# A change to a kernel

A Trainium2 kernel in raw Bass. Each change is traced through the code before it is run; then its result is given, and at the end why.

## The inputs

From the reference program:

~~~python
D_MODEL = 1024
BATCH = 1
SEQ = 512
DEPTH = 1
CHUNK = 64
HEAD_DIM = 64
N_HEADS_FOX = 8
N_HEADS_CHUNK = 8
WIDTH_FOX = N_HEADS_FOX * HEAD_DIM
WIDTH_CHUNK = N_HEADS_CHUNK * HEAD_DIM
LEFT_CHUNKS = 8
BAND_CHUNKS = LEFT_CHUNKS + 1
REL_CLIP = 128
Q_BLOCK = 128
D_FF = 2816
CONV_WIDTH = 3
LN_EPS = 1e-5
N_MOD = 6
PROJ_SIZES = (WIDTH_FOX, WIDTH_FOX, WIDTH_FOX, N_HEADS_FOX,
              WIDTH_CHUNK, WIDTH_CHUNK, WIDTH_CHUNK, D_MODEL, D_MODEL)
PROJ_COLS = sum(PROJ_SIZES)
DEPTH_2 = 2
N_MIXERS = 2
N_META = 16
N_HEADS = 16
QK_NOPE_DIM = 64
QK_ROPE_DIM = 32
QK_HEAD_DIM = QK_NOPE_DIM + QK_ROPE_DIM
V_HEAD_DIM = 64
Q_LORA_RANK = 384
KV_LORA_RANK = 256
ROPE_THETA = 10000.0
POOL_WINDOWS = (2, 4, 8, 16)
N_POOL_GROUPS = len(POOL_WINDOWS)
POOL_GROUP_DIM = D_MODEL // N_POOL_GROUPS
NORM_EPS = 1e-6
N_MLA_LAYERS = len(range(0, DEPTH_2, N_MIXERS))
N_POOL_LAYERS = DEPTH_2 - N_MLA_LAYERS
_drawn_inputs = setup_inputs
def setup_inputs(seed=0):
    out = dict(first_inputs(seed))
    for name, value in second_inputs(seed + 1).items():
        if name != "x":
            out[name + "_2"] = value
    return out
def setup_inputs(seed=0):
    import zlib
    import numpy as np
    out = dict(_drawn_inputs(seed))
    spreads = {}
    factors = {'rel_bias': 2.98, 'conv_b': 5.038, 'b_ada': 2.886, 'ffn_conv_b_2': 5.217}
    for name, (base, spread) in spreads.items():
        noise = np.random.default_rng([zlib.crc32(name.encode()), seed]).standard_normal(out[name].shape)
        drawn = base * np.exp(spread * noise) if base else spread * noise
        out[name] = __import__('jax').numpy.asarray(drawn.astype(out[name].dtype))
    for name, factor in factors.items():
        out[name] = (out[name] * factor).astype(out[name].dtype)
    return out
~~~

## The kernel

This version passes the check below. Parts that the changes do not touch are left out, as marked.

~~~python
from contextlib import ExitStack
import concourse.bass as bass
from concourse import mybir
P = 128
D = 1024
KD = D // P
S1 = 512
META = 16
S2 = S1 + META
H1 = 8
H2 = 16
FF = 2816
KF = FF // P
QB = 128
RQ, RKV = 384, 256
NOPE, ROPE = 64, 32
POOLS = (2, 4, 8, 16)
ALPHA = 2.0 ** 0.25
LN_EPS, RMS_EPS = 1e-5, 1e-6
BLK = 1024
C_PAD = P - META
SHIFT = 16
RING = 4
# ... lines 24 to 29 left out
ds = bass.ds
# ... lines 31 to 37 left out
BLK0, _n = {}, 0
for _name, _b, _t in STAGES:
    BLK0[_name] = _n
# ... lines 41 to 43 left out
BATCH = {
    "forget": [(1, 0, 0)], "qk": [(4, 3, 0)], "v": [(4, 3, 0)],
    "merge": [(4, 3, 0), (4, 5, 0), (4, 9, 0), (4, 11, 0)],
    "out": [(4, 3, 0)], "up_a": [(4, 3, 0)], "down_a": [(4, 11, 0)], "dqkv": [(4, 3, 0), (2, 5, 0)],
    "uq": [(2, 0, 0), (2, 1, 2), (2, 2, 0), (2, 3, 2)], "uk": [(4, 0, 0), (4, 1, 0)],
    "uv": [(5, 0, 0), (5, 1, 0)], "wo": [(4, 3, 0)],
# ... lines 50 to 54 left out
TAILS = {"wo": (1, 4), "down_b": (1, 4), "pool": (0, 8), "down_c": (1, 4)}
TAIL_N = {name: j for j, name in enumerate(TAILS)}
TAIL0 = {name: sum(n for _, n in list(TAILS.values())[:j]) for name, j in TAIL_N.items()}
def tiles_in(name, k, before=None):
    return sum(1 for n, _, p in BATCH[name][:before] for j in range(n) if (p + j) % 4 == k)
# ... lines 60 to 65 left out
def free_before(name, batch, i, g=0):
# ... lines 67 to 72 left out
ATT = {"mla": (TILES2, KEYS2, S2, H2 // 2, 256)}
STG = {"mla": ("q", "k", "v")}
# ... lines 75 to 79 left out
COL2 = 248
# ... lines 81 to 98 left out
def program(nc, xT, meta, stream, ada, vecs, consts, rel, rope, yT):
    with ExitStack() as ctx:
        def sb(name, cols, dt=F32):
            return ctx.enter_context(nc.sbuf_tensor(name, [P, cols], dt))
        def region(*tensors):
            with ExitStack() as over:
                return [over.enter_context(nc.sbuf_tensor(n, [P, c], dt)) for n, c, dt in tensors]
        def sem(name):
            return ctx.enter_context(nc.semaphore(name))
        X = sb("X", KD * S2)
        (PT_hi, PT_lo) = region(("PT_hi", 2 * 4 * 256, F32R), ("PT_lo", 2 * 4 * 256, F32R))
        w_raw = sb("w_raw", RING * BLK)
        w_hi = sb("w_hi", RING * BLK, F32R)
        w_lo = sb("w_lo", RING * BLK, F32R)
        (work_r,) = region(("work_r", 4 * S2, F32R))
        work = sb("work", 4 * S2)
# ... lines 115 to 119 left out
        ones = sb("ones", P)
        ident_bf = sb("ident_bf", P, BF16)
        causal_bf = sb("causal_bf", P, BF16)
        chunk_bf = sb("chunk_bf", P, BF16)
        ident_r = sb("ident_r", P, F32R)
# ... lines 125 to 131 stand in the diff
        (_, QK, XC, ada_w, ada_acc) = region(
            ("shift", SHIFT, F32), ("QK", 16 * S1, F32), ("XC", KD * S2, F32), ("ada_w", 4 * D, F32),
            ("ada_acc", D, F32))
        (_, _, V_hi, V_lo, rel_raw, rel_hi, rel_lo, q_hi, q_lo, k_hi, k_lo, sel_bf, F_bf, F_tmp) = region(
# ... lines 136 to 139 left out
        (O_split, mg_hi, mg_lo, gate, acc) = region(
            ("O_split", SHIFT + 16 * S1, F32R), ("mg_hi", KD * S1, F32R), ("mg_lo", KD * S1, F32R),
            ("gate", 4 * S1, F32), ("acc", 4 * S1, F32))
        mid_hi, mid_lo = region(("mid_hi", KF * S2, F32R), ("mid_lo", KF * S2, F32R))
# ... lines 144 to 153 stand in the diff
        PS = ctx.enter_context(nc.psum_tensor("PS", [P, 4, 2 * 512], F32))
        w_in = [sem(f"w_in{i}") for i in range(RING)]
        w_hi_ok, w_lo_ok = sem("w_hi_ok"), sem("w_lo_ok")
        w_used = sem("w_used")
        full = sem("full")
        free = [sem(f"free{i}") for i in range(4)]
        x_in, cst_in, set_up, tab_in = sem("x_in"), sem("cst_in"), sem("set_up"), sem("tab_in")
        dve, act = sem("dve_step"), sem("act_step")
        ada_in = [sem(f"ada_in{i}") for i in range(4)]
        ada_used, ada_mm, cond_ok = sem("ada_used"), sem("ada_mm"), sem("cond_ok")
        n_mean, n_xc, n_sq, n_sq_used, n_ln, n_r0, n_rs = (
            sem(s) for s in ("n_mean", "n_xc", "n_sq", "n_sq_used", "n_ln", "n_r0", "n_rs"))
        sq4_ok, sum4_ok = sem("sq4_ok"), sem("sum4_ok")
        x4_ok = sem("x4_ok")
        xr_ok = sem("xr_ok")
        x_ok = sem("x_ok")
        t_ok, t_hi, h_ok = sem("t_ok"), sem("t_hi"), sem("h_ok")
# ... lines 171 to 177 stand in the diff
        rel_in, rel_ok, rh_ok, rl_ok = sem("rel_in"), sem("rel_ok"), sem("rh_ok"), sem("rl_ok")
        s1_full, nmax1_ok, p1_ok, pn1_ok = sem("s1_full"), sem("nmax1_ok"), sem("p1_ok"), sem("pn1_ok")
        pt1_full, pt1_hi, pt1_lo, pv1_done = sem("pt1_full"), sem("pt1_hi"), sem("pt1_lo"), sem("pv1_done")
        o1_hi, o1_lo = sem("o1_hi"), sem("o1_lo")
        stg_hi, stg_lo = sem("stg_hi"), sem("stg_lo")
        s_full, nmax_ok = sem("s_full"), sem("nmax_ok")
        p_ok, pn_ok = sem("p_ok"), sem("pn_ok")
        pt_full, pt_hi, pt_lo = sem("pt_full"), sem("pt_hi"), sem("pt_lo")
        pv_done = sem("pv_done")
        o_hi, o_lo = sem("o_hi"), sem("o_lo")
# ... lines 188 to 201 left out
        def ht(t, k, n=S1):
            return t[:, k * S2:k * S2 + n]
# ... lines 204 to 243 left out
        def v1(name, i):
            c = VEC[name]
            if isinstance(i, int):
                return vec[:, c + i:c + i + 1]
            return vec[:, ds(i + c, 1)]
        def wtile(t, slot, kk, m, cols=4):
# ... lines 250 to 253 left out
        def psum2(k):
            return PS[:, k, COL2:COL2 + S2]
        def psumT(k, T):
            return psum1(k) if T == S1 else psum2(k)
        def wait_tile(eng, name, bi, i, g=0):
            n, end, _ = BATCH[name][bi]
            if i == n - 1:
                eng.wait_ge(w_used, g * NB[name] + (BLK0[name] + end + 1 + RING))
            else:
                per = sum(x[0] - 1 for x in BATCH[name])
                own = sum(x[0] - 1 for x in BATCH[name][:bi])
                eng.wait_ge(full, g * per + (FULL0[name] + own + i + 1))
        def wait_out(eng, name, bi, i, g=0):
            eng.wait_ge(free[(BATCH[name][bi][2] + i) % 4], free_before(name, bi, i, g) + 2)
# ... lines 268 to 283 left out
        def out_sem(name, bi, i):
            return free[(BATCH[name][bi][2] + i) % 4]
        class Chain:
            def __init__(self, eng, s):
                self.eng, self.s, self.base, self.k, self.g, self.per = eng, s, 0, 0, None, 0
            def done(self, ins):
                ins.then_inc(self.s, 1)
                self.k += 1
            def wait(self, back=0):
                n = self.base + self.k - back
                self.eng.wait_ge(self.s, n if self.g is None else self.g * self.per + n)
# ... lines 295 to 299 left out
        def over_pairs(eng, pairs, U, step, chain=None, per=0):
# ... lines 301 to 314 left out
        def head_raw(name, p, par):
            if name == "q":
                return Q2[:, ds(p * (2 * S2) + par * S2, S2)]
            if name == "k":
                return K2[64 * par:64 * par + 64, ds(p * S2, S2)]
            return v_raw2[:, :].rearrange("p (t c) -> p t c", t=5)[:, :, ds(p * P + par * 64, 64)]
        def head_part(name, par, hi):
            if name in ("q", "k"):
                t = {("q", 1): q2_hi, ("q", 0): q2_lo, ("k", 1): k2_hi, ("k", 0): k2_lo}[name, hi]
                return t[0 if name == "q" else 64 * par:P if name == "q" else 64 * par + 64,
# ... lines 325 to 330 stand in the diff
        def k_raw1(p):
            o = (p // FOX1) * 8 + 4 + p % FOX1
            return QK[:, o * S1:(o + 1) * S1]
        def k_part1(t, p):
            return t[:, (p % 2) * S1:(p % 2 + 1) * S1]
        def rel_part1(t, p, par=None):
# ... lines 337 to 357 left out
        def _(sp):
# ... lines 359 to 410 left out
        def _(pe):
            cnt_ = {"sq": 0, "norm": 0}
            pe.sem_inc(w_used, RING)
            pe.sem_inc(pt_full, 2)
            pe.sem_inc(pv_done, 2)
            def spans(T):
                return [(0, S1, 0)] if T == S1 else [(0, HALF2, COL2), (HALF2, S2, COL2)]
            def mm3(out, w_h, w_l, x_h, x_l, cuts, start, stop):
                last = None
                for i, (w, x) in enumerate(((w_l, x_h), (w_h, x_l), (w_h, x_h))):
                    for a, b, c0 in cuts:
                        last = pe.matmul(out[:, c0 + a:c0 + b], w, x[:, a:b], start=start and i == 0,
                                         stop=stop and i == 2)
# ... lines 424 to 430 stand in the diff
                    kk = kks[bi_] if isinstance(kks, tuple) else kks
                    pe.wait_ge(w_lo_ok, n + (b + 1 + RING))
                    for m in range(tiles):
                        if bi_ == 0:
                            begin(name, bi, m, g)
                        for k in range(kk):
                            kt = done + k
                            if m == 0 and h_ready is not None:
                                pe.wait_ge(h_ready[0], h_ready[1] + kt + 1)
                            xh, xl = x(kt)
                            last = mm3(PS[:, m, :], wtile(w_hi, slot, k, m, cols), wtile(w_lo, slot, k, m, cols),
                                       xh, xl, spans(T), bi_ == 0 and k == 0,
                                       bi_ == len(blocks) - 1 and k == kk - 1)
                        if bi_ == len(blocks) - 1 and m < tiles - 1:
# ... lines 445 to 451 stand in the diff
                        if four and k == first:
                            pe.wait_ge(x4_ok, four)
                        elif ready is not None:
                            pe.wait_ge(ready[0], ready[1] + k + 1)
                        x = ht(m_out, 0) if four and k == first else src(k)
                        for a, b, c0 in spans(T):
# ... lines 458 to 472 stand in the diff
                return lambda k: (ht(H_hi, k, T), ht(H_lo, k, T))
            def attention1():
                def scores(n):
# ... lines 476 to 485 left out
                    for j, (l, r) in enumerate(((q_lo, kh), (q_hi, kl), (q_hi, kh))):
                        for par in range(2):
                            rows = slice(64 * par, 64 * par + 64)
                            pe.matmul(scores1(n, par)[:, 0:w], l[rows, qs], r[rows, 0:w], start=j == 0, stop=False,
                                      skip_group_check=True)
                    for par in range(2):
# ... lines 492 to 496 left out
                        else:
                            lo = 0 if i else P
# ... lines 499 to 551 left out
                tiles, keys, T, pairs, c0 = ATT["mla"]
# ... lines 553 to 758 left out
            def pool_half(s):
                for b in range(2):
                    n = BLK0["pool"] + b
                    slot = n % RING
# ... lines 763 to 788 left out
            def norm_after(nxt, n, T, ready, mean, src, four=0):
                for k in (0, 1):
                    pe.wait_ge(free[k], FREE0[nxt][k] + 1)
                norm(n, T, ready, mean, src, four)
            norm_after("up_a", KD, S1, (x_ok, 0), True, x1, 1)
            norm_after("up_a", KD, S1, (x_ok, 8), True, x1)
            ffn1("up_a", "down_a", S1, 8)
# ... lines 796 to 813 stand in the diff
                            last = mm3(PS[:, m, :], wtile(w_hi, slot, k, j, 2), wtile(w_lo, slot, k, j, 2),
                                       xh, xl, spans(S2), k == 0, k == 2)
                        last.then_inc(full if j == 0 else w_used, 1)
            pe.wait_ge(h_ok, 29)
            for b in range(2):
                slot = (BLK0["uk"] + b) % RING
                pe.wait_ge(w_lo_ok, BLK0["uk"] + b + 1 + RING)
# ... lines 821 to 829 left out
            for b in range(2):
                slot = (BLK0["uv"] + b) % RING
# ... lines 832 to 871 left out
            head("up_c", "pool", 1, KD + len(POOL_DVE))
            ffn2("up_c", "down_c", 2 * KF)
            sum_squares("down_c", 1)
# ... lines 875 to 881 stand in the diff
                gp.tensor_tensor(w_lo[:, o], w_raw[:, o], w_hi[:, o].bitcast(F32), ALU.subtract)\
                  .then_inc(w_lo_ok, 1)
            def lower_blocks(a, b):
                while a % RING and a < b:
                    lower(a, a % RING)
                    a += 1
                turns = (b - a) // RING
                if turns:
                    with gp.Fori(0, turns) as g:
                        for j in range(RING):
                            lower(g * RING + (a + j), j)
                for n in range(a + turns * RING, b):
                    lower(n, n % RING)
            def lower_heads1():
# ... lines 896 to 905 left out
                def lower_rel(p):
                    gp.wait_ge(rh_ok, p - FOX1 + 1)
                    gp.tensor_tensor(rel_part1(rel_lo, p), rel_raw[:, :], rel_part1(rel_hi, p).bitcast(F32),
                                     ALU.subtract).then_inc(rl_ok, 1)
                for p in range(PAIRS1):
                    lower_k(p)
                    lower_q(p, 0)
                    if p >= FOX1:
# ... lines 914 to 955 stand in the diff
                j = TAIL_N[name]
                for k in range(KD):
                    gp.wait_ge(wm_ok[s], j * KD + k + 1)
                    gp.tensor_tensor(hf(X, k, s), hf(X, k, s), hf(work, k % 2, s), ALU.add).then_inc(xh_ok[s], 1)
            gchain = Chain(gp, gp_step)
            def pooled_gp(s):
# ... lines 962 to 975 left out
                two, four = KD + POOL_SUM0[2], KD + POOL_SUM0[2] + 1
# ... lines 977 to 1019 left out
        def _(act_):
            cnt_ = {"sq": 0, "xc": 0, "ln": 0, "t": 0, "four": 0}
            chain = Chain(act_, act)
            act_.sem_inc(p_ok, 2)
            def log_and_exp():
                act_.preload_act_table_set("natural_log_exp_and_others")
            def copy(out, in_, scale=1.0):
                return act_.activation(out, in_, ACT.Copy, scale=scale)
            def upper(name, b, g=0):
                n = BLK0[name] + b
                slot = n % RING
# ... lines 1031 to 1038 stand in the diff
                    while b < end + RING:
                        upper(name, b, g)
                        b += 1
                    if take is not None:
                        take(bi)
                while b < NB[name] + RING:
                    upper(name, b, g)
                    b += 1
            def loop(name, turns, take=None, per=0):
                with act_.Fori(0, turns) as g:
                    chain.turn(g, per)
                    stage(name, g, None if take is None else lambda bi: take(g, bi))
                chain.end(turns)
            def norm(n, T, eps, src, ready, mean=False):
                if cnt_["t"]:
                    act_.wait_ge(h_ok, cnt_["t"])
                bufs = 4 if mean else 2
                for k in range(n):
                    if mean:
                        cnt_["xc"] += 1
                        act_.wait_ge(n_xc, cnt_["xc"])
                    else:
                        ready(k)
                    if k >= bufs:
                        act_.wait_ge(n_sq_used, cnt_["sq"] + 1 - bufs)
# ... lines 1064 to 1076 stand in the diff
                    act_.activation(x1(k), x1(k), ACT.Identity, bias=v1(bias, k), scale=v1(gain, k)).then_inc(x_ok, 1)
            def take_first(name):
                cnt_["four"] += 1
                def take(_):
                    for m in range(4):
                        wait_tile(act_, name, 0, m)
                        tile = ht(m_out, m, S2)
                        copy(tile, psum2(m)).then_inc(out_sem(name, 0, m), 1)
# ... lines 1085 to 1094 left out
            def take_half(name, s, tiles=range(4), scale=None):
                four = TAILS[name][1] == 4
# ... lines 1097 to 1127 left out
            def split(n, T, hi, scale=None, shift=None):
                for k in range(n):
                    cnt_["t"] += 1
                    act_.wait_ge(t_ok, cnt_["t"])
                    if scale is not None:
                        w = ht(work, k % 2, T)
                        chain.done(act_.activation(w, w, ACT.Identity, bias=mod[:, shift * 8 + k:shift * 8 + k + 1],
                                                   scale=modp[:, scale * 8 + k:scale * 8 + k + 1]))
                        chain.wait()
                    copy(hi(k), ht(work, k % 2, T)).then_inc(t_hi, 1)
# ... lines 1138 to 1156 left out
            def attention1():
                def exps(n, par):
# ... lines 1159 to 1162 left out
                    act_.activation(p_buf1(n, par), scores1(n, par)[:, 0:keys_to1(n)], ACT.Exp,
                                    bias=small[:, c:c + 1], accum_out=small[:, 4 + c:5 + c]).then_inc(p1_ok, 1)
# ... lines 1165 to 1194 left out
                            round_rel1(nxt)
                    if i == 1 and p:
                        take_out(p - 1)
# ... lines 1198 to 1213 stand in the diff
                    act_.wait_ge(pt_full, p * U + (t + 1))
                    act_.activation(ht(work, t % 2, S2)[0:qn, 0:ke], PS[0:qn, t % 2, c0:c0 + ke],
                                    ACT.Exp, bias=small[0:qn, t % 2:t % 2 + 1],
                                    accum_out=small[0:qn, 2 + t % 2:3 + t % 2]).then_inc(p_ok, 1)
                def weights(p, w):
                    par, i = divmod(w, nq)
                    q0, qn, _ = tiles[i]
                    act_.wait_ge(pt_full, p * U + (w + 3))
                    if i in (0, 2):
                        act_.wait_ge(pv_done, p * 4 + (2 * par + 1 + i // 2))
# ... lines 1224 to 1232 left out
                def step(p, t, first, last):
# ... lines 1234 to 1239 left out
                    if i < ns:
                        if par == 0:
                            stage_head(p, 1, i)
                        elif not last:
# ... lines 1244 to 1252 stand in the diff
            def ffn(up, down, T, layer, mid0):
                def take(g, _):
                    act_.wait_ge(midl_ok, g * 2 + (mid0 + 1))
                    for m in range(4):
                        wait_tile(act_, up, 0, m, g)
                        c = layer * 8 * KF + 4 * m
                        act_.activation(ht(work, m, T), psumT(m, T), ACT.Identity,
                                        bias=v1("conv", g * 16 + (c + 3)), scale=v1("conv", g * 16 + (c + 2)))\
# ... lines 1261 to 1300 left out
            def take_merge(g, bi):
                for m in range(4):
# ... lines 1303 to 1307 left out
                        wait_tile(act_, "merge", bi, m, g)
                        act_.activation(gate[:, m * S1:(m + 1) * S1], psum1(m), ACT.Sigmoid)\
                            .then_inc(out_sem("merge", bi, m), 1)
                    if bi == 3:
                        act_.wait_ge(a_ok, g * 4 + (4 + m + 1))
                        copy(mg_hi[:, ds((g * 4 + m) * S1, S1)], acc[:, m * S1:(m + 1) * S1]).then_inc(mh_ok, 1)
# ... lines 1314 to 1318 left out
            norm(KD, S1, 0, lambda k: ht(XC, k), None, True)
            split(KD, S1, lambda k: ht(H_hi, k), 4, 3)
            ffn("up_a", "down_a", S1, 0, 0)
# ... lines 1322 to 1360 stand in the diff
                c = 2 * TAIL_N[name]
                root(0, c + 2)
                root(1, c + 1)
# ... lines 1364 to 1415 left out
        def _(v):
            cnt_ = {"r0": 0, "mean": 0, "hi": 0}
# ... lines 1418 to 1424 left out
            v.sem_inc(a_ok, 4)
            v.sem_inc(ml_ok, 4)
            def loop(turns, per, body):
                with v.Fori(0, turns) as g:
                    chain.turn(g, per)
                    body(g)
                chain.end(turns)
            def less_mean(n, T, src, xc):
                cnt_["mean"] += 1
                v.wait_ge(n_mean, cnt_["mean"])
# ... lines 1435 to 1448 stand in the diff
                chain.done(v.tensor_tensor(a, a, b, ALU.mult))
                chain.wait()
                v.scalar_tensor_tensor(rs, a, 1.5, r0, ALU.add, ALU.mult).then_inc(n_rs, 1)
                v.wait_ge(n_rs, cnt_["r0"])
            def split(n, T, make, hi, lo):
                for k in range(n + 1):
                    if k < n:
                        if k >= 2:
                            v.wait_ge(h_ok, cnt_["hi"])
                        make(k, ht(work, k % 2, T)).then_inc(t_ok, 1)
                    if k:
                        cnt_["hi"] += 1
                        v.wait_ge(t_hi, cnt_["hi"])
                        v.tensor_tensor(lo(k - 1), ht(work, (k - 1) % 2, T), hi(k - 1).bitcast(F32), ALU.subtract)\
                            .then_inc(h_ok, 1)
# ... lines 1464 to 1473 left out
            def ada_part(c, g=None, k0=0, k1=KD):
                for k in range(k0, k1):
# ... lines 1476 to 1479 left out
                    if k == 0:
                        ins = v.tensor_scalar(ada_acc[:, :], w, cond[:, 0:1], None, ALU.mult)
                    else:
                        v.wait_ge(ada_used, off(n + 4, 8))
                        ins = v.scalar_tensor_tensor(ada_acc[:, :], w, cond[:, k:k + 1], ada_acc[:, :],
# ... lines 1485 to 1601 left out
                tiles, keys, T, pairs, c0 = ATT["mla"]
# ... lines 1603 to 1659 left out
                        wait_tile(v, "merge", bi, m, g)
                        v.tensor_tensor(am if bi == 1 else gm, psum1(m), gm, ALU.mult)\
                            .then_inc(out_sem("merge", bi, m), 1)
# ... lines 1663 to 1729 left out
            def scaled(src, gain, i0):
                return lambda k, out: v.scalar_tensor_tensor(out, src(k), v1(gain, i0 + k), RS[:, :],
                                                             ALU.mult, ALU.mult)
# ... lines 1733 to 1739 left out
            def root(s, c):
                a_, b_, r0 = hf(work, 0, s), hf(work, 1, s), hf(work, 3, s)
# ... lines 1742 to 1792 left out
            def pooled_dve(s):
                pooled(v, chain, (3,), s, th_ok[s])
                pooled(v, chain, (4, 5), s, th_ok[s])
                lower_pooled(s, (3,))
                pooled(v, chain, (6, 7), s, th_ok[s])
# ... lines 1798 to 1812 stand in the diff
                chain.done(v.tensor_tensor(w, w, sin_t[r, :], ALU.mult))
# ... lines 1814 to 1852 stand in the diff
            for k in range(KD):
                weigh("wo", 0, "mix_post", 0, k)
            before_up("wo", "mix_post", 0, 0, 0, 0)
# ... lines 1856 to 1880 left out
def rows(a):
# ... lines 1882 to 1886 left out
    at = [0]
# ... lines 1888 to 1891 left out
    def cut(m, c0, width, kk=2):
# ... lines 1893 to 1908 left out
        both = np.stack([a, b], 2).reshape(D, 2 * FF)
# ... lines 1910 to 1920 left out
    rope = m[:, RQ + RKV:]
# ... lines 1922 to 1951 left out
    for name, src in (("mix_pre", "norm_mix_pre_2"), ("mix_post", "norm_mix_post_2"),
                      ("ffn_pre", "norm_ffn_pre_2"), ("ffn_post", "norm_ffn_post_2"),
                      ("q_norm", "mla_q_norm_2"), ("kv_norm", "mla_kv_norm_2"), ("pool_scale", "pool_scale_2")):
# ... lines 1955 to 1961 left out
    for taps, bias in layers:
# ... lines 1963 to 1998 left out
~~~

## The check

Each version is built for the chip and then run in the instruction-level simulator with its race detector on. The run must end, and the outputs must be finite and agree with the reference within bounds. A version can fail by a data race, a semaphore race, a deadlock, NaN or inf, wrong values, a read of memory that it has not written, or a refusal by the build. The simulator fills memory that was never written with NaN and refuses most reads of bytes that still belong to an earlier tile. The race detector takes semaphore waits and drains, with what follows from them, as order. Queue order serves between TensorE's matmuls and transposes, except in the row-tile case below; on another engine it does not order a compute instruction's write after an earlier compute instruction's read, whatever the distance. It also counts as data races, when nothing orders them, two engines on one PSUM bank and 32-partition quadrant, reads included; two matmuls from different row tiles of one tiling mode into one bank and quadrant; and two Pool instructions in which different Q7 cores both read or both write the same 16 partitions, the cores being counted from each operand's start partition. A wait on an engine's compute instruction covers its earlier compute instructions. Most reads of SBUF or PSUM bytes last written under another tensor's name are refused, padding included.

## Change 1, to the kernel above

~~~diff
--- before.py
+++ after.py
@@ -125,7 +125,8 @@
         cond = sb("cond", 8)
         small = sb("small", 12)
         (m_out,) = region(("m_out", KD * S2, F32))
-        v_raw2, kr = region(("v_raw2", 5 * D, F32), ("kr", S2, F32))
+        v_raw2, kr, v2_hi, v2_lo = region(("v_raw2", 5 * D, F32), ("kr", S2, F32), ("v2_hi", 2 * 5 * P, F32R),
+                                          ("v2_lo", 2 * 5 * P, F32R))
         (_, sqx) = region(("over_H_hi", KD * S2, F32), ("sqx", KD * S2, F32))
         H_hi = sb("H_hi", KD * S2, F32R)
         H_lo = sb("H_lo", KD * S2, F32R)
@@ -144,10 +145,10 @@
         (Q2, K2, c_hi, c_lo, cos_t, sin_t) = region(
             ("Q2", H2 * S2, F32), ("K2", KD * S2, F32), ("c_hi", 5 * S2 + C_PAD, F32R),
             ("c_lo", 5 * S2 + C_PAD, F32R), ("cos_t", S2, F32), ("sin_t", S2, F32))
-        (_, _, q2_hi, q2_lo, k2_hi, k2_lo, v2_hi, v2_lo, PT2_hi, PT2_lo) = region(
-            ("over_Q2", H2 * S2, F32), ("over_K2", KD * S2, F32), ("q2_hi", 2 * S2, F32R), ("q2_lo", 2 * S2, F32R),
-            ("k2_hi", 2 * S2, F32R), ("k2_lo", 2 * S2, F32R), ("v2_hi", 2 * 5 * P, F32R),
-            ("v2_lo", 2 * 5 * P, F32R), ("PT2_hi", 4 * S2, F32R), ("PT2_lo", 4 * S2, F32R))
+        (_, _, PT2_hi, PT2_lo, _, q2_hi, q2_lo, k2_hi, k2_lo) = region(
+            ("over_Q2", H2 * S2, F32), ("over_K2", KD * S2, F32), ("PT2_hi", 4 * S2, F32R), ("PT2_lo", 4 * S2, F32R),
+            ("over_c", 2560, F32), ("q2_hi", 2 * S2, F32R), ("q2_lo", 2 * S2, F32R),
+            ("k2_hi", 2 * S2, F32R), ("k2_lo", 2 * S2, F32R))
         (OQ_lo, OK_hi) = region(("OQ_lo", H2 * S2 - SHIFT, F32R), ("OK_hi", SHIFT + KD * S2, F32R))
         (pool_s, pool_o, pool_c) = region(
             ("pool_s", (KD + 20) * PADDED, F32), ("pool_o", KD * S2, F32), ("pool_c", KD * 16, F32))
@@ -171,7 +172,6 @@
         f_z, f_ln, f_ok = sem("f_z"), sem("f_ln"), sem("f_ok")
         zero_ok = sem("zero_ok")
         q_ok = sem("q_ok")
-        rw_ok, rq_ok = sem("rw_ok"), sem("rq_ok")
         kr_ok, rope_hi, rope_lo = sem("kr_ok"), sem("rope_hi"), sem("rope_lo")
         vh_ok = sem("vh_ok")
         kh_ok, kl_ok, qh_ok, ql_ok = sem("kh_ok"), sem("kl_ok"), sem("qh_ok"), sem("ql_ok")
@@ -325,6 +325,12 @@
                          par * S2:(par + 1) * S2]
             t = (v2_hi if hi else v2_lo)[:, par * 5 * P:(par + 1) * 5 * P].rearrange("p (t c) -> p t c", t=5)
             return t[:, :, par * 64:par * 64 + 64]
+        def doubled(t, n, slot):
+            x = t[:, slot * BLK:slot * BLK + 6 * P].rearrange("p (k j c) -> p k j c", k=3, j=2)
+            return ((x[:, :, 0, 0:96], x[:, :, 0, 0:96]), (x[:, :, 1, 32:P], x[:, :, 1, 32:P]),
+                    (x[:, :, 0, 96:P], x[:, :, 0, 64:96]), (x[:, :, 1, 0:32], x[:, :, 1, 32:64]))
+        TURNED = (slice(64, P), slice(0, 64))
+        PLAIN = (slice(0, 64), slice(64, P))
         def q_raw1(p, i):
             o = (p // FOX1) * 8 + p % FOX1
             return QK[:, o * S1 + i * QB:o * S1 + (i + 1) * QB]
@@ -424,7 +430,7 @@
                 return last
             def begin(name, batch, i, g):
                 pe.wait_ge(free[(BATCH[name][batch][2] + i) % 4], free_before(name, batch, i, g) + 1)
-            def batch(name, bi, g, n, blocks, tiles, kks, cols, x, T, h_ready=None):
+            def batch(name, bi, g, n, blocks, tiles, kks, cols, x, T, h_ready=None, between=None):
                 done = 0
                 for bi_, b in enumerate(blocks):
                     slot = (BLK0[name] + b) % RING
@@ -445,7 +451,9 @@
                             last.then_inc(full, 1)
                     last.then_inc(w_used, 1)
                     done += kk
-            def norm(n, T, ready, mean, src, four=0):
+                    if between is not None and bi_ == 0:
+                        between()
+            def norm(n, T, ready, mean, src, four=0, bank=0, square_of=None):
                 if mean:
                     first = 3 if four else 0
                     for k in range(first, n):
@@ -458,15 +466,15 @@
                             last = pe.matmul(PS[:, 1, c0 + a:c0 + b], ones[:, :], x[:, a:b],
                                              start=k == first, stop=k == n - 1)
                     last.then_inc(n_mean, 1)
-                if cnt_["norm"]:
+                if cnt_["norm"] and square_of is None:
                     pe.wait_ge(n_rs, cnt_["norm"])
                 cnt_["norm"] += 1
                 for k in range(n):
                     cnt_["sq"] += 1
                     pe.wait_ge(n_sq, cnt_["sq"])
                     for a, b, c0 in spans(T):
-                        square = ht(work, k % (4 if mean else 2), T)
-                        last = pe.matmul(PS[:, 0, c0 + a:c0 + b], ones[:, :], square[:, a:b],
+                        square = square_of(k) if square_of is not None else ht(work, k % (4 if mean else 2), T)
+                        last = pe.matmul(PS[:, bank, c0 + a:c0 + b], ones[:, :], square[:, a:b],
                                          start=k == 0, stop=k == n - 1)
                     last.then_inc(n_sq_used, 1)
             def hx(T):
@@ -796,18 +804,23 @@
             norm_after("dqkv", KD, S1, (x_ok, 16), True, x1, 2)
             norm(KD, S2, None, False, None)
             batch("dqkv", 0, 0, BLK0["dqkv"], range(4), 4, 2, 4, hx(S2), S2, (h_ok, 16))
-            batch("dqkv", 1, 0, BLK0["dqkv"], range(4, 6), 2, 4, 2, hx(S2), S2)
-            norm_after("uq", 3, S2, None, False, None)
-            norm(2, S2, None, False, None)
-            pe.wait_ge(n_rs, cnt_["norm"])
+            def q_squares():
+                wait_out(pe, "dqkv", 0, 2)
+                norm(3, S2, None, False, None, bank=2, square_of=lambda k: ht(work, k, S2))
+            batch("dqkv", 1, 0, BLK0["dqkv"], range(4, 6), 2, 4, 2, hx(S2), S2, between=q_squares)
             cx = lambda o: (lambda k: (ht(c_hi, o + k, S2), ht(c_lo, o + k, S2)))
-            with pe.Fori(0, 2) as g:
+            for g in range(2):
                 for b in range(4):
                     slot = (BLK0["uq"] + b) % RING
+                    if g == 0 and b == 1:
+                        wait_out(pe, "dqkv", 0, 3)
+                        norm(2, S2, None, False, None, bank=3, square_of=lambda k: ht(K2, 2 + k, S2))
                     pe.wait_ge(w_lo_ok, g * 4 + (BLK0["uq"] + b + 1 + RING))
                     for j in range(2):
                         m = (2 * b + j) % 4
                         begin("uq", b, j, g)
+                        if g == 0 and m == 3 and b == 1:
+                            pe.wait_ge(n_rs, cnt_["norm"])
                         for k in range(3):
                             pe.wait_ge(h_ok, 24 + k + 1)
                             xh, xl = cx(0)(k)
@@ -875,7 +888,6 @@
         @block.gpsimd
         def _(gp):
             gp.sem_inc(w_lo_ok, RING)
-            gp.sem_inc(rq_ok, 2)
             def lower(n, slot):
                 gp.wait_ge(w_hi_ok, n + 1)
                 o = slice(slot * BLK, (slot + 1) * BLK)
@@ -914,42 +926,48 @@
                         lower_rel(p)
                     for i in range(1, NQ1):
                         lower_q(p, i)
-            def split_heads2():
+            def lower_doubled(n):
+                slot = n % RING
+                gp.wait_ge(w_hi_ok, n + 1)
+                parts = zip(doubled(w_lo, n, slot), doubled(w_raw, n, slot), doubled(w_hi, n, slot))
+                for i, ((lo, _), (_, raw), (hi, _)) in enumerate(parts):
+                    ins = gp.tensor_tensor(lo, raw, hi.bitcast(F32), ALU.subtract)
+                    if i == 3:
+                        ins.then_inc(w_lo_ok, 1)
+            def split_head2(p, par, first=0, last=3):
                 ns = len(STG["mla"])
-                with gp.Fori(0, ATT["mla"][3]) as p:
-                    for par in range(2):
-                        for j, name in enumerate(STG["mla"]):
-                            n = par * ns + j
-                            gp.wait_ge(stg_hi, p * (2 * ns) + (n + 1))
-                            if par or j:
-                                gp.wait_ge(stg_lo, p * (2 * ns) + n)
-                            gp.tensor_tensor(head_part(name, par, 0), head_raw(name, p, par),
-                                             head_part(name, par, 1).bitcast(F32), ALU.subtract)\
-                              .then_inc(stg_lo, 1)
+                for j in range(first, last):
+                    n = par * ns + j
+                    gp.wait_ge(stg_hi, p * (2 * ns) + (n + 1))
+                    if not (isinstance(p, int) and p + n == 0):
+                        gp.wait_ge(stg_lo, p * (2 * ns) + n)
+                    name = STG["mla"][j]
+                    gp.tensor_tensor(head_part(name, par, 0), head_raw(name, p, par),
+                                     head_part(name, par, 1).bitcast(F32), ALU.subtract).then_inc(stg_lo, 1)
             lower_blocks(0, BLK0["merge"] + RING)
             lower_heads1()
-            lower_blocks(BLK0["merge"] + RING, BLK0["uq"] + RING)
-            with gp.Fori(0, 2) as g:
-                for bi in range(4):
-                    n = BLK0["uq"] + RING + bi
-                    gp.wait_ge(rq_ok, g * 8 + (2 * bi + 2))
-                    lower(g * 4 + n, n % RING)
-                    gp.wait_ge(w_lo_ok, g * 4 + (n + 1 + RING))
-                    for j in range(2):
-                        r = slice(64, 96) if j == 0 else slice(32, 64)
-                        gp.wait_ge(rw_ok, g * 8 + (2 * bi + j + 1))
-                        q = Q2[r, ds((g * 8 + (2 * bi + j)) * S2, S2)]
-                        gp.tensor_tensor(q, q, ht(work, j, S2)[r, :], ALU.add).then_inc(rq_ok, 1)
-            gp.wait_ge(rq_ok, H2 + 2)
-            lower_blocks(BLK0["uk"] + RING, BLK0["wo"] + RING)
-            gp.wait_ge(w_lo_ok, BLK0["wo"] + 2 * RING)
-            for par, r in ((0, slice(64, 96)), (1, slice(32, 64))):
+            lower_blocks(BLK0["merge"] + RING, BLK0["uq"])
+            for n in range(BLK0["uq"], BLK0["uk"]):
+                lower_doubled(n)
+            lower_blocks(BLK0["uk"], BLK0["wo"])
+            gp.wait_ge(w_lo_ok, BLK0["wo"] + RING)
+            for par, rows in enumerate(TURNED):
                 gp.wait_ge(rope_hi, par + 1)
-                gp.tensor_tensor(k2_lo[r, par * S2:(par + 1) * S2], kr[r, :],
-                                 k2_hi[r, par * S2:(par + 1) * S2].bitcast(F32), ALU.subtract)\
+                gp.tensor_tensor(k2_lo[rows, par * S2:(par + 1) * S2], kr[rows, :],
+                                 k2_hi[rows, par * S2:(par + 1) * S2].bitcast(F32), ALU.subtract)\
                   .then_inc(rope_lo, 1)
-            gp.wait_ge(rope_lo, 2)
-            split_heads2()
+                gp.wait_ge(rope_lo, par + 1)
+            lower_blocks(BLK0["wo"], BLK0["wo"] + 2)
+            gp.wait_ge(w_lo_ok, BLK0["wo"] + 2 + RING)
+            split_head2(0, 0, 0, 2)
+            gp.wait_ge(stg_lo, 2)
+            lower_blocks(BLK0["wo"] + 2, BLK0["wo"] + 3)
+            split_head2(0, 0, 2, 3)
+            lower_blocks(BLK0["wo"] + 3, BLK0["wo"] + 4)
+            with gp.Fori(0, ATT["mla"][3] - 1) as p:
+                split_head2(p, 1)
+                split_head2(p + 1, 0)
+            split_head2(ATT["mla"][3] - 1, 1)
             def lower_one(name, b):
                 lower(BLK0[name] + b, (BLK0[name] + b) % RING)
             def add_x(name, s):
@@ -1031,8 +1049,14 @@
                 per = NB[name]
                 act_.wait_ge(w_in[slot], g * (16 * per // RING) + 16 * (n // RING + 1))
                 act_.wait_ge(w_used, g * per + (n + 1))
-                o = slice(slot * BLK, (slot + 1) * BLK)
-                copy(w_hi[:, o], w_raw[:, o]).then_inc(w_hi_ok, 1)
+                if isinstance(g, int) and BLK0["uq"] <= n + g * per < BLK0["uk"]:
+                    for i, ((out, _), (_, raw)) in enumerate(zip(doubled(w_hi, n, slot), doubled(w_raw, n, slot))):
+                        ins = copy(out, raw)
+                        if i == 3:
+                            ins.then_inc(w_hi_ok, 1)
+                else:
+                    o = slice(slot * BLK, (slot + 1) * BLK)
+                    copy(w_hi[:, o], w_raw[:, o]).then_inc(w_hi_ok, 1)
             def stage(name, g=0, take=None):
                 b = RING
                 for bi, (_, end, _) in enumerate(BATCH[name]):
@@ -1064,13 +1088,13 @@
                     act_.activation(ht(work, k % bufs, T), src(k), ACT.Square).then_inc(n_sq, 1)
                     cnt_["sq"] += 1
                 deviation(n, T, eps)
-            def deviation(n, T, eps):
+            def deviation(n, T, eps, bank=0, t=None):
+                ln, r0 = t if t is not None else (ht(work, 2, T), ht(work, 3, T))
                 act_.wait_ge(n_sq_used, cnt_["sq"])
                 cnt_["ln"] += 1
-                act_.activation(ht(work, 2, T), psumT(0, T), ACT.Ln, bias=v1("eps", eps),
-                                scale=1.0 / (n * P)).then_inc(n_ln, 1)
+                act_.activation(ln, psumT(bank, T), ACT.Ln, bias=v1("eps", eps), scale=1.0 / (n * P)).then_inc(n_ln, 1)
                 act_.wait_ge(n_ln, cnt_["ln"])
-                act_.activation(ht(work, 3, T), ht(work, 2, T), ACT.Exp, scale=-0.5).then_inc(n_r0, 1)
+                act_.activation(r0, ln, ACT.Exp, scale=-0.5).then_inc(n_r0, 1)
             def affine(gain, bias, n0):
                 for k in range(KD):
                     act_.wait_ge(xr_ok, n0 + k + 1)
@@ -1198,16 +1222,16 @@
                 for par in range(2):
                     weights(STEPS1 - 1, par)
                 take_out(PAIRS1 - 1)
+            def stage_head(p, par, j):
+                name = STG["mla"][j]
+                if name == "v" and not (isinstance(p, int) and p + par == 0):
+                    act_.wait_ge(pv_done, p * 4 + 2 * par)
+                copy(head_part(name, par, 1), head_raw(name, p, par)).then_inc(stg_hi, 1)
             def attention2():
                 tiles, keys, T, pairs, c0 = ATT["mla"]
                 nq = len(tiles)
                 U = 2 * nq
                 ns = len(STG["mla"])
-                def stage_head(p, par, j):
-                    name = STG["mla"][j]
-                    if name == "v" and not (isinstance(p, int) and p + par == 0):
-                        act_.wait_ge(pv_done, p * 4 + 2 * par)
-                    copy(head_part(name, par, 1), head_raw(name, p, par)).then_inc(stg_hi, 1)
                 def exps(p, t):
                     q0, qn, ke = tiles[t % nq]
                     act_.wait_ge(nmax_ok, p * U + (t + 1))
@@ -1244,9 +1268,6 @@
                             stage_head(p + 1, 0, i)
                     if t == 2 and not first:
                         take_out(p - 1)
-                act_.wait_ge(pv_done, 2)
-                for i in range(ns):
-                    stage_head(0, 0, i)
                 over_pairs(act_, pairs, U, step)
                 weights(pairs - 1, U - 1)
                 take_out(pairs - 1)
@@ -1322,39 +1343,67 @@
             norm(KD, S1, 0, x1, None, True)
             affine("ln2_g", "ln2_b", KD)
             act_.wait_ge(w_used, BLK0["dqkv"] + RING)
-            act_.dma_start(cos_t[:, :], rope[0]).then_inc(tab_in, 16)
+            act_.dma_start(cos_t[32:96, :], rope[0][32:96]).then_inc(tab_in, 16)
+            act_.dma_start(cos_t[0:32, :], rope[1][32:64]).then_inc(tab_in, 16)
+            act_.dma_start(cos_t[96:P, :], rope[1][64:96]).then_inc(tab_in, 16)
             act_.dma_start(sin_t[:, :], rope[1]).then_inc(tab_in, 16)
             act_.wait_ge(x_in, 32)
             x2 = lambda k: ht(X, k, S2)
             x_new = lambda base: (lambda k: act_.wait_ge(x_ok, base + k + 1))
             norm(KD, S2, 1, x2, x_new(24))
             split(KD, S2, lambda k: ht(H_hi, k, S2))
-            stage("dqkv")
-            norm(3, S2, 1, lambda k: ht(Q2, k, S2), lambda k: wait_out(act_, "dqkv", 0, k))
+            for b in range(RING, 2 * RING):
+                upper("dqkv", b)
+            act_.wait_ge(h_ok, cnt_["t"])
+            for k in range(3):
+                wait_out(act_, "dqkv", 0, k)
+                act_.activation(ht(work, k, S2), ht(Q2, k, S2), ACT.Square).then_inc(n_sq, 1)
+                cnt_["sq"] += 1
+            wait_out(act_, "dqkv", 0, 3)
+            act_.activation(ht(K2, 2, S2), ht(Q2, 3, S2), ACT.Square).then_inc(n_sq, 1)
+            upper("dqkv", 2 * RING)
+            deviation(3, S2, 1, 2)
             split(3, S2, lambda k: ht(c_hi, k, S2))
-            norm(2, S2, 1, lambda k: ht(Q2, 3 + k, S2),
-                 lambda k: wait_out(act_, "dqkv", k, 3 if k == 0 else 0))
-            split(2, S2, lambda k: ht(c_hi, 3 + k, S2))
-            def take_uq(g, bi):
-                for j in range(2):
-                    m = BATCH["uq"][bi][2] + j
-                    wait_tile(act_, "uq", bi, j, g)
-                    act_.activation(Q2[:, ds((g * 8 + (2 * bi + j)) * S2, S2)], psum2(m), ACT.Copy,
-                                    scale=(NOPE + ROPE) ** -0.5).then_inc(q_ok, 1)
-            loop("uq", 2, take_uq)
+            wait_out(act_, "dqkv", 1, 0)
+            act_.activation(ht(K2, 3, S2), ht(Q2, 4, S2), ACT.Square).then_inc(n_sq, 1)
+            cnt_["sq"] += 2
+            upper("dqkv", 2 * RING + 1)
+            def take_uq(g, bi, j):
+                m = BATCH["uq"][bi][2] + j
+                wait_tile(act_, "uq", bi, j, g)
+                o = (g * 8 + 2 * bi + j) * S2
+                act_.activation(Q2[PLAIN[j], o:o + S2], PS[PLAIN[j], m, COL2:COL2 + S2], ACT.Copy,
+                                scale=(NOPE + ROPE) ** -0.5).then_inc(q_ok, 1)
+            def take_uqs(g, bi):
+                take_uq(g, bi, 0)
+                if (g, bi) == (0, 1):
+                    for k in range(2):
+                        cnt_["t"] += 1
+                        act_.wait_ge(t_ok, cnt_["t"])
+                        copy(ht(c_hi, 3 + k, S2), ht(K2, 2 + k, S2)).then_inc(t_hi, 1)
+                take_uq(g, bi, 1)
+                if (g, bi) == (0, 0):
+                    deviation(2, S2, 1, 3, (ht(K2, 4, S2), ht(K2, 5, S2)))
+            for g in range(2):
+                stage("uq", g, lambda bi: take_uqs(g, bi))
             def take_uk(bi):
                 for m in range(4):
                     wait_tile(act_, "uk", bi, m)
                     copy(ht(K2, 4 * bi + m, S2), psum2(m)).then_inc(out_sem("uk", bi, m), 1)
+                if bi == 0:
+                    for par, rows in enumerate(TURNED):
+                        act_.wait_ge(kr_ok, 2 * par + 2)
+                        copy(k2_hi[rows, par * S2:(par + 1) * S2], kr[rows, :]).then_inc(rope_hi, 1)
             stage("uk", 0, take_uk)
+            wait_out(act_, "uq", 0, 0)
+            stage_head(0, 0, 0)
+            wait_out(act_, "uk", 0, 0)
+            stage_head(0, 0, 1)
             stage("uv")
             for k in range(4):
                 act_.wait_ge(free[k], FREE0["wo"][k] + 1)
-            act_.wait_ge(rq_ok, H2 + 2)
-            act_.wait_ge(zero_ok, 4)
-            act_.wait_ge(kr_ok, 2)
-            for par, r in ((0, slice(64, 96)), (1, slice(32, 64))):
-                copy(k2_hi[r, par * S2:(par + 1) * S2], kr[r, :]).then_inc(rope_hi, 1)
+            act_.wait_ge(zero_ok, 2)
+            stage_head(0, 0, 2)
             act_.wait_ge(zero_ok, 6)
             attention2()
             def before_up(name, s0):
@@ -1435,14 +1484,14 @@
                 for k in range(n):
                     v.scalar_tensor_tensor(xc(k), psumT(1, T), -1.0 / (n * P), src(k), ALU.mult, ALU.add)\
                         .then_inc(n_xc, 1)
-            def norm(n, T, eps, src=None, xc=None):
+            def norm(n, T, eps, src=None, xc=None, bank=0, t=None):
                 if xc is not None:
                     less_mean(n, T, src, xc)
                 cnt_["r0"] += 1
-                a, b, r0 = ht(work, 0, T), ht(work, 1, T), ht(work, 3, T)
+                a, b, r0 = t if t is not None else (ht(work, 0, T), ht(work, 1, T), ht(work, 3, T))
                 rs = RS[:, 0:T]
                 v.wait_ge(n_ln, cnt_["r0"])
-                chain.done(v.tensor_scalar(b, psumT(0, T), 1.0 / (n * P), eps, ALU.mult, ALU.add))
+                chain.done(v.tensor_scalar(b, psumT(bank, T), 1.0 / (n * P), eps, ALU.mult, ALU.add))
                 v.wait_ge(n_r0, cnt_["r0"])
                 chain.done(v.scalar_tensor_tensor(a, r0, -0.5, r0, ALU.mult, ALU.mult))
                 chain.wait()
@@ -1798,15 +1847,33 @@
                 lower_pooled(s, (4, 5, 6, 7))
             norm(KD, S2, RMS_EPS)
             split(KD, S2, scaled(x2, "mix_pre", 0), h2, l2)
-            for t in (PT2_hi, PT2_lo):
-                v.memset(t[:, :].bitcast(F32), 0.0).then_inc(zero_ok, 1)
-            for bi, m, dst in [(0, i, ht(Q2, i, S2)) for i in range(4)] + [(1, 0, ht(Q2, 4, S2)), (1, 1, kr[:, :])]:
+            def take_dqkv(bi, m, dst):
                 wait_tile(v, "dqkv", bi, m)
                 v.tensor_copy(dst, psum2(m)).then_inc(out_sem("dqkv", bi, m), 1)
-            v.wait_ge(tab_in, 32)
-            wait_out(v, "dqkv", 1, 1)
+            for t in (c_hi, c_lo):
+                chain.done(v.memset(t[:, 5 * S2:].bitcast(F32), 0.0))
+            for i in range(4):
+                take_dqkv(0, i, ht(Q2, i, S2))
+            norm(3, S2, RMS_EPS, bank=2)
+            take_dqkv(1, 0, ht(Q2, 4, S2))
+            split(3, S2, scaled(lambda k: ht(Q2, k, S2), "q_norm", 0), lambda k: ht(c_hi, k, S2),
+                  lambda k: ht(c_lo, k, S2))
+            take_dqkv(1, 1, kr[:, :])
+            def take_uq(g, bi, j):
+                m = BATCH["uq"][bi][2] + j
+                o = (g * 8 + 2 * bi + j) * S2
+                rows = TURNED[j]
+                v.wait_ge(q_ok, g * 8 + (2 * bi + j + 1))
+                v.scalar_tensor_tensor(Q2[rows, o:o + S2], PS[rows, m, COL2:COL2 + S2], (NOPE + ROPE) ** -0.5,
+                                       cos_t[rows, :], ALU.mult, ALU.mult).then_inc(out_sem("uq", bi, j), 1)
+            def lower_kv(k):
+                cnt_["hi"] += 1
+                v.wait_ge(t_hi, cnt_["hi"])
+                v.tensor_tensor(ht(c_lo, 3 + k, S2), ht(K2, 2 + k, S2), ht(c_hi, 3 + k, S2).bitcast(F32),
+                                ALU.subtract).then_inc(h_ok, 1)
             swap = [(i + ROPE // 2) % ROPE for i in range(ROPE)]
-            for r in (slice(32, 64), slice(64, 96)):
+            def turn_kr(par):
+                r, twice = ((slice(64, 96), slice(96, P)), (slice(32, 64), slice(0, 32)))[par]
                 w = ht(K2, 0, S2)[r, :]
                 chain.done(v.stream_shuffle(w, kr[r, :], swap))
                 chain.wait()
@@ -1814,39 +1881,35 @@
                 chain.done(v.tensor_tensor(kr[r, :], kr[r, :], cos_t[r, :], ALU.mult))
                 chain.wait()
                 v.tensor_tensor(kr[r, :], kr[r, :], w, ALU.add).then_inc(kr_ok, 1)
-            for t in (c_hi, c_lo):
-                chain.done(v.memset(t[:, 5 * S2:].bitcast(F32), 0.0))
-            norm(3, S2, RMS_EPS)
-            split(3, S2, scaled(lambda k: ht(Q2, k, S2), "q_norm", 0), lambda k: ht(c_hi, k, S2),
-                  lambda k: ht(c_lo, k, S2))
-            norm(2, S2, RMS_EPS)
-            split(2, S2, scaled(lambda k: ht(Q2, 3 + k, S2), "kv_norm", 0), lambda k: ht(c_hi, 3 + k, S2),
-                  lambda k: ht(c_lo, 3 + k, S2))
-            def take_uq(g):
-                s = (NOPE + ROPE) ** -0.5
-                for bi in range(4):
-                    for j in range(2):
-                        m = BATCH["uq"][bi][2] + j
-                        r = slice(64, 96) if j == 0 else slice(32, 64)
-                        q = Q2[r, ds((g * 8 + (2 * bi + j)) * S2, S2)]
-                        w = ht(work, j, S2)[r, :]
-                        v.wait_ge(rq_ok, g * 8 + (2 * bi + j + 1))
-                        v.wait_ge(q_ok, g * 8 + (2 * bi + j + 1))
-                        chain.done(v.scalar_tensor_tensor(q, PS[r, m, COL2:COL2 + S2], s, cos_t[r, :], ALU.mult,
-                                                          ALU.mult))
-                        v.stream_shuffle(w, PS[r, m, COL2:COL2 + S2], swap).then_inc(out_sem("uq", bi, j), 1)
-                        wait_out(v, "uq", bi, j, g)
-                        v.scalar_tensor_tensor(w, w, s, sin_t[r, :], ALU.mult, ALU.mult).then_inc(rw_ok, 1)
-            v.wait_ge(h_ok, cnt_["hi"])
-            loop(2, 8, take_uq)
-            chain.wait()
+                v.wait_ge(kr_ok, 2 * par + 1)
+                chain.done(v.stream_shuffle(w, kr[r, :], swap))
+                chain.wait()
+                v.tensor_scalar(kr[twice, :], w, -1.0, None, ALU.mult).then_inc(kr_ok, 1)
+            v.wait_ge(tab_in, 64)
+            wait_out(v, "dqkv", 1, 1)
+            take_uq(0, 0, 0)
+            take_uq(0, 0, 1)
+            norm(2, S2, RMS_EPS, bank=3, t=(ht(K2, 6, S2), ht(K2, 7, S2), ht(K2, 5, S2)))
+            for k in range(2):
+                scaled(lambda k: ht(Q2, 3 + k, S2), "kv_norm", 0)(k, ht(K2, 2 + k, S2)).then_inc(t_ok, 1)
+            take_uq(0, 1, 0)
+            lower_kv(0)
+            lower_kv(1)
+            take_uq(0, 1, 1)
+            for n in range(4, H2):
+                take_uq(n // 8, n % 8 // 2, n % 2)
+                if n in (6, 9):
+                    turn_kr(n // 9)
+                if n in (11, 13):
+                    v.memset((v2_hi if n == 11 else v2_lo)[:, :].bitcast(F32), 0.0).then_inc(zero_ok, 1)
             for bi in range(2):
                 for t in range(5):
                     wait_tile(v, "uv", bi, t)
                     o = t * D + bi * 512
                     v.tensor_copy(v_raw2[:, o:o + 512], PS[:, t % 4, 0:512]).then_inc(out_sem("uv", bi, t), 1)
-            for t in (k2_hi, k2_lo, v2_hi, v2_lo):
-                v.memset(t[:, :].bitcast(F32), 0.0).then_inc(zero_ok, 1)
+            for t in (PT2_hi, PT2_lo):
+                for a in (S2, 3 * S2 + 256):
+                    v.memset(t[:, a:a + P].bitcast(F32), 0.0).then_inc(zero_ok, 1)
             attention2()
             add_four(1)
             root(0, 1)
~~~

### Trace

1. Hunks in order.
   - v2_hi and v2_lo move beside v_raw2 and kr.
   - The attention region is reordered: PT2 comes before a 2560-column gap, then q2 and k2.
   - Semaphores rw_ok and rq_ok go.
   - `doubled`, TURNED and PLAIN are new.
   - PE: `batch` gets `between`, and `norm` gets `bank` and `square_of`. The q norm runs inside dqkv batch 1 on bank 2, the kv norm on bank 3 inside uq.
   - Pool: `lower_doubled`, new order of rope, lowering and head splits.
   - ACT: doubled uppers, split cos_t loads, early k2 and head staging.
   - DVE: pads, q rotation as one multiply, `turn_kr`, narrower PT2 memsets.

2. Space. The m_out, v_raw2 and sqx regions precede H_hi at one base. v_raw2 ends at 20480, kr at 22592, v2_hi at 27712 and v2_lo at 32832, below the 33792 of H_hi plus H_lo. The second region is 50688 + 16896 + 10240 + 16896 = 94720 bytes, the same sum as before.

3. Does q2 or k2 overlap live cos_t or sin_t? Q2 to sin_t is 33792 + 16896 + 22016 + 4224 = 76928 bytes. q2_hi starts at 50688 + 16896 + 10240 = 77824, past that end. PT2 overlies c_hi and c_lo. Its memsets follow the final `wait_tile(v, "uv", bi, t)`, a w_used wait that covers the last PE read of c.

4. v2 lies over H_lo. Its memsets run at n = 11 and 13, after DVE has consumed uq tiles; PE issued those after dqkv, H_lo's last reader here. ACT waits `zero_ok, 2` before staging v and 6 before attention. Two plus four increments match.

5. Algebra of the rotation. Slot rows 64:96 hold q·cos. Rows 96:128 hold the copied q times cos_t[96:P], loaded from `rope[1][64:96]`, the signed sine. The k side puts the turned k in 64:96 and −shuffle of it in 96:128. Since swap(q)·sin·k equals q·(swapped sin)·(swapped k), and the usual signed sine changes sign on a swap, the minus fits. Head 1 mirrors this in rows 0:64. Every row of k2 is now written: 64 by `stage_head`, 64 by the kr copy, so its memset is not needed.

6. Doubled weights. dqkv has six blocks, so `upper("dqkv", b)` for 4..9 covers dqkv 4, 5 and uq 0..3. The printed calls are 4..7, 8 and 9. The test `BLK0["uq"] <= n + g * per < BLK0["uk"]` with per 4 makes uq 4..7 doubled at g=0 and uk/uv blocks plain at g=1. Pool doubles the same eight. The four parts cover 768 columns, which is what uq's k=3 by two tiles needs. Only part 3 increments, and a wait on it covers the earlier parts.

7. q norm. PE finishes dqkv block 4, increments w_used, then runs `q_squares` on bank 2 after `wait_out(pe, "dqkv", 0, 2)`. ACT has issued three squares beforehand; its wait for block 4 (`upper("dqkv", 2 * RING)`) is met by that earlier w_used increment. Could ACT squares overwrite work slots still read? `act_.wait_ge(h_ok, cnt_["t"])` follows all DVE lowering, and DVE had waited for n_r0, which covers the old Exp read of slot 2. Ln writes work 2 only after n_sq_used.

8. Bank 2 goes to uq b=1 next. PE waits h_ok 25..27 at b=0; those come after DVE read bank 2, and DVE waited n_ln, so ACT's read is covered. Banks 0 and 1 keep their open batch 1 groups undisturbed, since first_mm clears only its own bank, as the Trainium skill's PSUM page states.

9. kv norm, by hand.
   - ACT: square to K2 slot 2 (n_sq fourth), later slot 3 (fifth), then take n=0, n=1 and `deviation(2, S2, 1, 3, ...)`.
   - PE: b=0 tiles, then norm on bank 3, whose inputs exist already, so n_sq_used arrives.
   - DVE: n=0, n=1, norm in K2 slots 5..7, two t_ok increments, then q_ok 3.
   - ACT: take n=2, t_ok twice, c_hi copies. DVE: n=2, `lower_kv`.
   - PE waits n_rs before m=3, then n=3 proceeds. No cycle appears. h_ok ends at 24+3+2 = 29, as PE's uk wait requires.

10. Overwriting latents: Q2 slot 3 is written by ACT at n=3 after `act_.wait_ge(t_ok, ...)`, hence after DVE read it. ACT's own square read is covered through n_sq_used. Slots 0..2 are protected by PE's h_ok waits before any uq tile; slot 4 comes later than both.

11. ACT and DVE on one uq bank: rows split at 64, and DVE waits q_ok first, so neither a collision nor an early free remains. The single DVE read carries the free increment.

12. `turn_kr` runs at n=6 and n=9, scratch K2 slot 0. uk tile 0 needs bank 0 freed at n=12, later in DVE order. Within it, chain waits and `kr_ok, 2 * par + 1` order the printed reads and rewrites. ACT waits 2 and 4. The tab_in total is 4×16 = 64, waited in full.

13. RS is rewritten by the kv norm. Are the q reads of it finished? The chain waits inside norm stand on later DVE instructions and cover them.

14. Pool cores, counted from start partitions. Before rope, w_lo_ok reaches `BLK0["wo"] + RING`. Start 64 is followed by rope_lo 1, then start 0 by rope_lo 2. The k split at par 1, start 64, sits between stg_lo waits; the wait before it also covers the wo+3 lowering. These changes of start are ordered.

15. Cycle between Pool and ACT? rope_hi comes in `take_uk(0)`, whose uk weights are lowered before Pool waits for it. wo 0,1 uppers come in stage uk, stg_hi 1,2 after it, wo 2 in stage uv, then stg_hi 3. Pool's order agrees. `wait_out(act_, "uq", 0, 0)` covers Q2 slot 0's DVE rows, and that DVE instruction waited for ACT's half.

16. PT2 memsets shrink to columns 528..656 and 1840..1968. With key tile k at k·S2 and query groups starting at 0 and 256, these are (key 1, query tile 0) and (key 3, query tile 2), exactly the causal holes. The lines that write and read PT2 are left out, so the 16-row last tile cannot be settled here. A hole elsewhere would be a read under the c_hi name.

17. Weighing: no printed line yields a race or a cycle. The riskiest printed access is ACT's overwrite of Q2 slot 3, closed by the t_ok wait. The residual doubt is PT2's partial zeroing, which would fail as a stale read. The forecast is a pass.

Verdict before the run: it passes the check (chance of passing: 75 in 100).

### Result

The version passed the check. It also gave the right result on a Trainium2 chip.

## Why change 1 passed

A near version failed with a data race:

~~~text
RaceCondition: Serialization hazard (Pool instruction with Q7 core 4 reading SBUF partitions 64-79 then Pool instruction with Q7 core 0 reading SBUF partitions 64-79): the earlier instruction is Pool instruction #222 and engine Pool is only synchronized with Pool instructions through #219 when the current instruction issues; two Q7 cores both reading, or both writing, the same 16 SBUF partitions at the same time can corrupt data and hang the Pool engine (seen on trn2 hardware). Make the Pool engine wait for the earlier instruction's completion before it issues the current one.
Earlier instruction:
[cut]
~~~

From that version to this one:

~~~diff
--- before.py
+++ after.py
@@ -951,4 +951,5 @@
                 lower_doubled(n)
             lower_blocks(BLK0["uk"], BLK0["wo"])
+            gp.wait_ge(w_lo_ok, BLK0["wo"] + RING)
             for par, rows in enumerate(TURNED):
                 gp.wait_ge(rope_hi, par + 1)
~~~

The easiest place to break was the Pool queue where the rope split begins. `lower_blocks(BLK0["uk"], BLK0["wo"])` ends with full-height operands that start at partition 0, so core 4 reads partitions 64-79. The next Pool compute instruction takes `TURNED[0]`, `slice(64, P)`, from `kr` and `k2_hi`. Its start is 64, so core 0 reads partitions 64-79.

Neither `gp.wait_ge(rope_hi, par + 1)` nor queue order waits for the lowering. The message states the rule: Pool must wait for the earlier instruction's completion. The GPSIMD page of the Trainium skill likewise says that consecutive Pool instructions are no barrier between cores.

`gp.wait_ge(w_lo_ok, BLK0["wo"] + RING)` closes it. Pool starts the semaphore at RING and adds one per block, so that value is the increment of block `BLK0["wo"] - 1`. The near version lacks only this line. Its message names core 4 and then core 0 on partitions 64-79, with #222 not covered by a wait reaching #219. The likely pair is the last lowering and the first rope subtract; the cut message does not name them.

The earlier kernel had `gp.wait_ge(w_lo_ok, BLK0["wo"] + 2 * RING)` there. The later change of start, from 64 to 0, is kept by `gp.wait_ge(rope_lo, par + 1)`.

The trace in hindsight. The forecast was right. Step 14 decided it: it counted cores from the start partition and named the w_lo_ok wait before rope, the very line the near version lacks, though it did not name the pair or partitions 64-79. One detail is short: step 16 says a hole elsewhere would be read under the c_hi name, but PT2_lo from column 640 on lies over c_lo. 

Step 16 called the zeroed columns the causal holes with the PT2 lines left out, so that part was a guess. The passing run settles the doubt for the checker: 528 to 656 and 1840 to 1968, with the unseen writes, leave no read under an older name. The chip run separately gave the right result. The near version on a chip was not run.

To carry over. When a change reorders Pool work, compare the start partitions of Pool compute instructions; where two different cores would both read or both write the same 16 partitions, look for an explicit Pool drain or a Pool wait that covers the earlier one's completion, on its own increment or on that of a later Pool compute instruction.
